# A change to a kernel

A Trainium2 kernel in raw Bass. Each change is traced through the code before it is run; then its result is given, and at the end why.

## The inputs

From the reference program:

~~~python
D_MODEL = 1024
BATCH = 1
SEQ = 1024
DEPTH = 1
N_META = 16
SSM_WIDTH = D_MODEL // 2
SSM_GROUP = 16
SSM_GROUPS = SSM_WIDTH // SSM_GROUP
SSM_STATE = 64
MLSTM_WIDTH = D_MODEL // 2
MLSTM_HEADS = 4
MLSTM_HEAD_DIM = MLSTM_WIDTH // MLSTM_HEADS
MLSTM_CHUNK = 64
QK_CONV = 4
FFN_DIM = 2816
FFN_CONV = 3
NORM_EPS = 1e-6
PAD_LOG_INPUT_GATE = -1e4
IN_WIDTHS = (SSM_WIDTH, MLSTM_WIDTH, MLSTM_WIDTH, MLSTM_WIDTH, MLSTM_WIDTH, MLSTM_HEADS, MLSTM_HEADS, D_MODEL, D_MODEL)
IN_SPLITS = tuple(int(s) for s in np.cumsum(IN_WIDTHS)[:-1])
N_IN = int(sum(IN_WIDTHS))
HEAD_DIM = 64
D_MIX = D_MODEL
RWKV_WIDTH = D_MIX // 2
ATTN_WIDTH = D_MIX - RWKV_WIDTH
RWKV_HEADS = RWKV_WIDTH // HEAD_DIM
ATTN_HEADS = ATTN_WIDTH // HEAD_DIM
W_LORA = max(32, int(round(1.8 * RWKV_WIDTH ** 0.5 / 32)) * 32)
A_LORA = max(32, int(round(1.8 * RWKV_WIDTH ** 0.5 / 32)) * 32)
G_LORA = max(32, int(round(0.6 * RWKV_WIDTH ** 0.8 / 32)) * 32)
ATTN_COLS = 3 * ATTN_WIDTH
def setup_inputs(seed=0):
    out = dict(first_inputs(seed))
    for name, value in second_inputs(seed + 1).items():
        if name != "x":
            out[name + "_2"] = value
    return out
def setup_inputs(seed=0):
    import zlib
    import numpy as np
    out = dict(_drawn_inputs(seed))
    spreads = {}
    factors = {}
    for name, (base, spread) in spreads.items():
        noise = np.random.default_rng([zlib.crc32(name.encode()), seed]).standard_normal(out[name].shape)
        drawn = base * np.exp(spread * noise) if base else spread * noise
        out[name] = jnp.asarray(drawn.astype(out[name].dtype))
    for name, factor in factors.items():
        out[name] = (out[name] * factor).astype(out[name].dtype)
    return out
~~~

## The kernel

This version passes the check below. Parts that the changes do not touch are left out, as marked.

~~~python
from contextlib import ExitStack
import numpy as np
import concourse.bass as bass
from concourse import mybir
F = mybir.dt.float32
R = mybir.dt.float32r
ALU = mybir.AluOpType
ACT = mybir.ActivationFunctionType
AX_X = mybir.AxisListType.X
MUL, ADD, SUB, MAX, MIN = ALU.mult, ALU.add, ALU.subtract, ALU.max, ALU.min
T1 = 1040
CH1 = [(0, 264), (264, 264), (528, 512)]
T2 = 1024
# ... lines 14 to 21 left out
TWO_PI_HI = 6.28125
TWO_PI_LO = 0.0019353071795864769
# ... lines 24 to 29 stand in the diff
    for name, n in (("g_mix_pre", 8), ("g_mix_post", 8), ("wqk", 32), ("bqk", 8), ("bgate", 1), ("g_head", 4),
                    ("ssm_d", 4), ("g_ffn_pre", 8), ("g_ffn_post", 8), ("fconv", 66), ("fcb", 22),
                    ("mix_norm", 8), ("smix", 14), ("w0", 4), ("a0", 4), ("k_k", 4), ("k_a", 4), ("r_k", 4),
# ... lines 33 to 38 left out
END = "end of all"
class Signal:
    def __init__(self, sem):
        self.sem, self.n, self.at, self.total = sem, 0, {}, 0
# ... lines 43 to 48 left out
class Issued:
    def __init__(self, ins):
        self.ins = ins
    def then_inc(self, sig, event=None, by=1):
        sig.n += by
        if event is not None and not sig.total:
            sig.at[event] = sig.n
        if self.ins is not None:
            self.ins.then_inc(sig.sem, by)
        return sig.n
class Lane:
    def __init__(self, eng):
        self.eng, self.seen, self.tile, self.bg, self.rate = eng, {}, 0, [], 1
        self.hold, self.u_done, self.fine, self.due = True, 0, 0, 0.0
    def wait_ge(self, sig, event):
        v = sig.value(event)
        if v > self.seen.get(sig, 0):
            self.seen[sig] = v
            if self.eng is not None:
                self.eng.wait_ge(sig.sem, v)
    def after(self, sig):
        self.wait_ge(sig, sig.n)
# ... lines 71 to 82 left out
    def drain(self):
        while self.bg:
            self.step()
    def mm(self, out, a, b, start, stop, skip=False):
        e = self.eng
        if e is None:
            return Issued(None)
        if skip:
            return Issued(e.matmul(out, a, b, start=start, stop=stop, skip_group_check=True))
        return Issued(e.matmul(out, a, b, start=start, stop=stop))
    def tp(self, out, src, ident):
        return Issued(self.eng and self.eng.transpose(out, src, ident))
    def act(self, out, src, func, bias=None, scale=None, acc=None):
        kw = {}
        if bias is not None:
            kw["bias"] = bias
        if scale is not None:
            kw["scale"] = scale
        if acc is not None:
            kw["accum_out"] = acc
        return Issued(self.eng and self.eng.activation(out, src, func, **kw))
# ... lines 104 to 114 left out
    def cp(self, out, src):
        return Issued(self.eng and self.eng.activation(out, src, ACT.Copy))
    def tt(self, out, a, b, op):
        return Issued(self.eng and self.eng.tensor_tensor(out, a, b, op))
# ... lines 119 to 130 left out
    def vcopy(self, out, src):
        return Issued(self.eng and self.eng.tensor_copy(out, src))
# ... lines 133 to 140 left out
    def dma(self, out, src):
        return Issued(self.eng and self.eng.dma_start(out, src))
# ... lines 143 to 146 left out
class Banks:
    def __init__(self, tensors):
        self.t, self.n, self.order, self.read, self.of = tensors, 0, {}, {}, {}
    def take(self, P, group):
        n, old = self.n, self.order.get(self.n - len(self.t))
        self.n += 1
        self.order[n], self.of[group] = group, self.t[n % len(self.t)]
        if old in self.read:
            P.wait_ge(*self.read[old])
        return self.of[group]
    def __getitem__(self, group):
        return self.of.get(group, self.t[0])
    def done(self, group, sig, event):
        self.read[group] = (sig, event)
class Kernel:
    pass
class Split:
    def __init__(self, hi, lo, border):
        self.h, self.l, self.border = hi, lo, border
    def cut(self, t, k, c0, cn):
        n = c0 >= self.border
        return t[n][:, k, c0 - n * self.border:c0 - n * self.border + cn]
    def hi(self, k, c0, cn):
        return self.cut(self.h, k, c0, cn)
    def lo(self, k, c0, cn):
        return self.cut(self.l, k, c0, cn)
# ... lines 173 to 179 left out
def load_weight(D, K, i):
    if i < len(K.plan):
        _, src, kt = K.plan[i]
# ... lines 183 to 185 left out
        D.dma(K.raws[i % 2][:, 0:kt * 128], src).then_inc(K.raw[i % 2], ("in", i), by=16)
def split_act(A, K, i):
    if i < len(K.plan):
        kt = K.plan[i][2]
# ... lines 190 to 192 left out
        A.cp(K.his[i % 3][:, 0:kt * 128], K.raws[i % 2][:, 0:kt * 128]).then_inc(K.w.act, ("hi", i))
# ... lines 194 to 199 left out
def next_tile(L, K, ahead):
    i = L.tile
    L.tile += 1
# ... lines 203 to 209 stand in the diff
    wh, wl = shape(K.his[i % 3]), shape(K.los[i % 3])
# ... lines 211 to 217 stand in the diff
            x, y = X.hi(k, c0, cn), X.lo(k, c0, cn)
            P.mm(b[:, 0:cn], wh[:, k, :], x, k == 0, False)
            P.mm(b[:, 0:cn], wh[:, k, :], y, False, False)
            op = P.mm(b[:, 0:cn], wl[:, k, :], x, False, k == kt - 1)
            if k < kt - 1 and turns_at(cn, k):
                P.slots(1)
        op.then_inc(S.pe, (name, m, c))
        K.used[i] = (S.pe, (name, m, c))
        P.slots(1)
        if not P.fine:
            P.tick()
# ... lines 229 to 232 left out
class Temps:
    def __init__(self, tiles):
        self.t, self.n, self.read = tiles, {}, {}
    def take(self, L, user, writer):
        n = self.n.get(L, 0)
        self.n[L] = n + 1
        old = self.read.get((n - len(self.t)))
        if writer and old:
            for sig, event in old:
                L.wait_ge(sig, event)
        return n, self.t[n % len(self.t)]
    def done(self, n, *events):
        self.read[n] = events
def normalise_dve(V, K, S, H, rs, c, c0, cn, gname, tmp):
    for k in range(8):
        n, b = tmp.take(V, k, True)
        V.stt(b[:, 0:cn], H[:, k, c0:c0 + cn], K.vec(gname, k), rs[:, c0:c0 + cn], MUL, MUL).then_inc(S.dve, ("y", c, k))
# ... lines 250 to 265 left out
def normalised(P, S):
    def ready(k, c):
# ... lines 268 to 276 left out
def splits_act(A, S, srcs, X, chunks, ready, phased=False):
# ... lines 278 to 284 left out
def splits_rest(L, S, mine, own, srcs, X, chunks, ready, phased=False):
# ... lines 286 to 304 left out
def pause(n):
    for _ in range(n):
        yield
def prenorm_pe(P, K):
    S = K.pn
# ... lines 310 to 318 left out
    S = K.pn
# ... lines 320 to 334 left out
    S = K.pn
    V.step(8 * K0)
    K.tmp1.n[V] = 24
# ... lines 338 to 344 left out
    K.tmp1.n[G] = 24
# ... lines 346 to 357 left out
    s.V = K.VX[:, 0:8 * NB].rearrange("p (r c) -> p r c", r=2)
    s.X = K.VX[:, :].rearrange("p (r q c) -> p r q c", r=2, q=4)
# ... lines 360 to 429 left out
    S, s = K.ssm, ssm_views(K)
# ... lines 431 to 478 left out
    S, s = K.ssm, ssm_views(K)
# ... lines 480 to 509 left out
    S, s = K.ssm, ssm_views(K)
# ... lines 511 to 643 left out
        X = s.X
# ... lines 645 to 660 left out
    S, s = K.ssm, ssm_views(K)
# ... lines 662 to 685 left out
def in1_pe(P, K):
    ready = normalised(P, K.pn)
# ... lines 688 to 692 left out
    S = K.in1
# ... lines 694 to 700 left out
        elif name in "qk":
# ... lines 702 to 729 left out
    S = K.in1
# ... lines 731 to 761 left out
def ya_ready(L, K):
    def ready(k):
# ... lines 764 to 766 left out
    for sig in (K.in1.pe, K.in1.act, K.in1.dve, K.ssm.pe, K.ssm.act, K.ssm.dve, K.ssm.pool, K.pn.pool, *K.s1):
        L.wait_ge(sig, END)
def glu_pe(P, K):
    def ready(k, c):
# ... lines 771 to 775 left out
    S = K.glu
# ... lines 777 to 789 left out
    S = K.glu
# ... lines 791 to 812 left out
    S, g = K.mg, gate_views(K)
# ... lines 814 to 825 left out
    S, g = K.mg, gate_views(K)
# ... lines 827 to 830 left out
    A.act(g.a, g.a, ACT.Exp, scale=-1.0).then_inc(S.act)
    A.after(S.act)
    A.act(g.a, g.a, ACT.Ln, bias=K.one[32:36, :]).then_inc(S.act, "ln")
# ... lines 834 to 836 left out
    A.act(g.B, g.B, ACT.Exp, scale=-1.0).then_inc(S.act, "exp")
# ... lines 838 to 847 left out
    S, g = K.mg, gate_views(K)
# ... lines 849 to 877 left out
    for sig in (K.glu.pe, K.glu.act, K.glu.dve, K.glu.pool):
        L.wait_ge(sig, END)
def in2_act(A, K):
    S = K.in2
# ... lines 882 to 905 left out
    S = K.ml
# ... lines 907 to 939 left out
    S = K.ml
    g = gate_views(K)
    for h in range(4):
        q, k, V = K.m_q[h % 2], K.m_k[h % 2], K.m_V
# ... lines 944 to 986 left out
    S = K.ml
# ... lines 988 to 1034 left out
    S = K.ml
# ... lines 1036 to 1101 left out
    S = K.ml
# ... lines 1103 to 1111 left out
    for sig in (K.in2.pe, K.in2.act, K.ml.pe, K.ml.act, K.ml.dve, K.ml.pool, *K.s2):
# ... lines 1113 to 1115 left out
def merge_pe(P, K):
    S = K.me
    def ready(part):
# ... lines 1119 to 1126 left out
    S = K.me
# ... lines 1128 to 1146 left out
    S = K.me
# ... lines 1148 to 1161 left out
    S = K.me
# ... lines 1163 to 1187 left out
    S = K.me
# ... lines 1189 to 1202 left out
    S = K.me
    for sig in (*K.s1, *K.s2):
# ... lines 1205 to 1214 left out
    for sig in (K.me.pe, K.me.act, K.me.dve, K.me.pool):
# ... lines 1216 to 1219 left out
        self.S, self.cols, self.H, self.X, self.acc, self.rs, self.sq, self.t = S, cols, H, X, acc, rs, sq, t
# ... lines 1221 to 1227 left out
    S, cn = N.S, N.cols[c][1]
    if m > 2:
        A.wait_ge(S.dve, ("acc", c, m - 2))
    for sig, event in source:
# ... lines 1232 to 1235 left out
    S, cn = N.S, N.cols[c][1]
# ... lines 1237 to 1242 left out
    for n, (o, on) in enumerate(N.pieces(c)):
# ... lines 1244 to 1247 left out
    for n, (o, on) in enumerate(N.pieces(c)):
# ... lines 1249 to 1260 left out
    S, cn = N.S, N.cols[c][1]
# ... lines 1262 to 1280 left out
    S, cn = N.S, N.cols[c][1]
# ... lines 1282 to 1304 left out
    S, cn = N.S, N.cols[c][1]
# ... lines 1306 to 1320 left out
    S, cn = N.S, N.cols[c][1]
# ... lines 1322 to 1326 left out
    S = N.S
# ... lines 1328 to 1334 left out
        G.dma(out(m, c), N.h(m, c)).then_inc(stored[m], event, by=16)
def half_pieces(c):
    return ([0, 1], CHN[0:2]) if c == 0 else ([2], CHN[2:3])
def out1_pe(P, K):
    S = K.n2
    def ready(k, c):
        P.wait_ge(K.me.act, ("X", k, 528 if c == 2 else 14))
        P.wait_ge(K.me.dve, ("X", k, 528 if c == 2 else 14))
    for c in HALVES:
        ids, cols = half_pieces(c)
# ... lines 1345 to 1348 left out
        P.fine = 1
def out1_act(A, K):
    S = K.n2
    me_over(A, K)
    for c in HALVES:
        ids, cols = half_pieces(c)
# ... lines 1355 to 1362 left out
        A.bg.append(joined_act(A, K, K.N2, c, lambda L, c=c: L.wait_ge(S.pe, ("wout", c))))
        A.fine = 1
def out1_dve(V, K):
    S = K.n2
    me_over(V, K)
    for c in HALVES:
        ids, cols = half_pieces(c)
# ... lines 1370 to 1374 left out
        V.fine = 1
# ... lines 1376 to 1411 left out
def ffn_pe(P, K, f, ready):
    S = f.S
    for kind, i, g, cs in ffn_items():
        f0, nf = FQ[g]
        if kind == "gu":
            ids, cols = [], []
            for c in cs:
                ids, cols = ids + f.gate[c][0], cols + f.gate[c][1]
# ... lines 1420 to 1422 left out
        for n, c in enumerate(cs):
            if n == 0:
# ... lines 1425 to 1429 left out
                wh, wl = shape(K.his[t % 3]), shape(K.los[t % 3])
# ... lines 1431 to 1446 left out
    S = f.S
# ... lines 1448 to 1499 left out
def ffn_dve(V, K, f, before):
    S = f.S
    d = S.dve
    before(V)
    for kind, i, g, cs in ffn_items():
# ... lines 1505 to 1534 left out
        for c in cs:
            V.slots(nf)
            if g or not f.copies:
# ... lines 1538 to 1544 left out
                V.tt(h, h, K.fg[f.name + "d", g, i, c][:, 0:cn], ADD).then_inc(d, ("d", g, i, c))
# ... lines 1546 to 1557 left out
    for sig in (K.n2.pe, K.n2.act, K.n2.dve, K.n2.pool):
        L.wait_ge(sig, END)
def f1_over(L, K):
    for sig in (K.f1.pe, K.f1.act, K.f1.dve):
# ... lines 1562 to 1565 left out
def join1_sp(D, K, c):
    for sig in K.hs:
# ... lines 1568 to 1573 left out
    for m in range(8):
        D.dma(K.n3x[c][m], K.h1[:, m, 16 + 512 * c:528 + 512 * c]).then_inc(K.hin[c][m], ("n3", c), by=16)
RKV = [(j, n) for j in range(4) for n in range(3)]
IN3 = [(c, name, i) for c in HALVES for name, count in (("wa2", 1), ("gd2", 1), ("rkv", 12), ("aqkv", 12)) for i in range(count)]
# ... lines 1578 to 1597 stand in the diff
WIDE3 = [(16, 512), (528, 512)]
def n3_over(L, K):
    for sig in (K.n3.act, K.n3.dve, K.n3.pool, K.n3.pe):
        L.wait_ge(sig, END)
def in3_act(A, K):
    S = K.in3
    f1_over(A, K)
    for G in K.pG:
# ... lines 1606 to 1683 stand in the diff
        V.stt(dst, dst, vec, G[0:rows, 1:513], MUL, ADD).then_inc(d, ("mix", n))
def in3_sp(D, K):
    S = K.in3
    f1_over(D, K)
    D.dma(K.prot[:, :, :], K.I["a_rot"]).then_inc(K.rotl, by=16)
    for t in IN3:
        c, name, i = t
        next_tile(D, K, load_weight)
        if t == EARLY:
# ... lines 1693 to 1709 stand in the diff
            D.wait_ge(S.dve, ("turned", c, i))
        elif name == "aqkv":
            D.wait_ge(S.act, ("aqkv", c, i))
        else:
# ... lines 1714 to 1722 stand in the diff
    return slice(64 * c, 64 * c + 64)
# ... lines 1724 to 1727 left out
        S = D.S
# ... lines 1729 to 1738 left out
        self.X, self.Xt, self.Y, self.Ln = self.At, self.r, self.lw, self.a
        self.FT, self.O, self.Rh, self.S0 = self.At, self.a, self.lw, S["S0"][:, :]
        self.yc, self.sq, self.rs = self.kk, self.bn, self.cum
def half_over(L, S, u, own):
    if u:
        for sig in (S.pe, S.act, S.dve, S.pool):
            if sig is not own:
                L.wait_ge(sig, ("end", u - 1))
# ... lines 1747 to 1759 stand in the diff
        yield from pause(Q1)
        b = D.ps.take(P, ("n2", u))
        P.wait_ge(S.dve, ("kk2", u))
        P.mm(b[:, 0:512], K.ones64, x.bn, True, True).then_inc(S.pe, ("n2", u))
# ... lines 1764 to 1769 left out
        P.mm(b[:, 0:512], K.ones64, x.bon, True, True).then_inc(S.pe, ("bon", u))
        yield
        def turned(name, src):
# ... lines 1773 to 1814 left out
        for lv in range(5):
# ... lines 1816 to 1821 left out
            by = D.ps.take(P, ("Xt", u, lv))
# ... lines 1823 to 1861 left out
        P.wait_ge(S.dve, ("S", u, 8 - hf))
        P.wait_ge(S.dve, ("R", u))
# ... lines 1864 to 1870 left out
        P.mm(b[:, 0:512], K.ones64, x.yc, True, True).then_inc(S.pe, ("mu", u))
        yield from pause(1 + Q4)
        b = D.ps.take(P, ("var", u))
        P.wait_ge(S.dve, ("sq", u))
        P.mm(b[:, 0:512], K.ones64, x.sq, True, True).then_inc(S.pe, ("var", u))
# ... lines 1876 to 1888 stand in the diff
            A.wait_ge(S.pe, (name, u))
            A.act(out, D.ps[name, u][:, 0:512], ACT.Sigmoid, bias=K.vec(vec, j)).then_inc(a, (name, u))
# ... lines 1891 to 1909 left out
        A.act(x.lw, x.cum, ACT.Exp, scale=-1.0).then_inc(a, ("e3", u))
# ... lines 1911 to 1913 left out
        A.act(D.pc[:, :], by64(x.cum)[:, :, 63], ACT.Exp).then_inc(a, ("e5", u))
        yield
        def turned(name, out):
            A.wait_ge(S.pe, (name, u))
            A.cp(out, by64(D.ps[name, u][:, 0:512])).then_inc(a, (name, u))
# ... lines 1919 to 1934 left out
        def keep(name, out, shape=by64):
            A.wait_ge(S.pe, (name, u))
            A.cp(out, shape(D.ps[name, u][:, 0:512])).then_inc(a, (name, u))
# ... lines 1938 to 1963 left out
def rwkv_dve(V, K, g):
    D, S = K.rw[g], K.rws[g]
    x = Half(D)
# ... lines 1967 to 1972 stand in the diff
        yield
# ... lines 1974 to 1976 left out
        V.ts(x.kk, x.k, K.vec("k_k", j), None, MUL).then_inc(d)
# ... lines 1978 to 1989 left out
        V.ts(x.a, x.a, -1.0, K.vec("k_a", j), ADD, MUL).then_inc(d)
# ... lines 1991 to 1993 left out
        V.stt(x.bon, x.r, K.vec("r_k", j), x.k2, MUL, MUL).then_inc(d, ("bon0", u))
# ... lines 1995 to 1999 left out
        V.wait_ge(K.rl.pool, END)
        V.wait_ge(d, ("bon0", u))
        V.scan(x.cum, K.reset[:, :], x.lw, 0.0, MUL, ADD).then_inc(d, ("cum", u))
# ... lines 2003 to 2059 left out
        V.tt(by64(x.FT), id3, D.pc[:, :].unsqueeze(2).broadcast_to([128, 8, 64]), MUL).then_inc(d)
# ... lines 2061 to 2066 left out
        V.wait_ge(S.pe, ("R", u))
        V.tt(by64(x.Rh), by64(ps["R", u][:, 0:512]), x.AR[:, :, 1, :], ADD).then_inc(d, ("R", u))
        ps.done(("R", u), d, ("R", u))
# ... lines 2070 to 2083 stand in the diff
        V.stt(x.yc, ps["mu", u][:, 0:512], -1.0 / 64, x.yc, MUL, ADD).then_inc(d, ("mu", u))
        ps.done(("mu", u), d, ("mu", u))
# ... lines 2086 to 2093 left out
        V.ts(x.yc, x.yc, K.vec("ln_w", j), K.vec("ln_b", j), MUL, ADD).then_inc(d)
        V.after(d)
        V.tt(x.yc, x.yc, x.bon, ADD).then_inc(d)
# ... lines 2097 to 2102 stand in the diff
def rwkv_pool(G, K, g):
    D, S = K.rw[g], K.rws[g]
# ... lines 2105 to 2110 stand in the diff
        yield
        yield
        G.wait_ge(S.act, ("e4", u))
        G.after(S.pool)
        G.tt(x.k2, x.k2, x.kk, MUL).then_inc(S.pool, ("tk2b", u))
        S.pool.at["end", u] = S.pool.n
        yield from pause(52)
# ... lines 2118 to 2131 stand in the diff
    D.dma(K.aq[:, :], K.attn[j]).then_inc(K.a_ld, by=16)
    D.dma(K.ak[:, :], K.attn[4 + j]).then_inc(K.a_ld, by=16)
    if j:
        D.wait_ge(S.pe, ("t", j - 1, 15))
# ... lines 2136 to 2152 stand in the diff
        P.wait_ge(K.a_ld, ("in", j))
        for c in (0, 4):
            b = ps.take(P, ("v", j, c))
# ... lines 2156 to 2159 left out
        def scores(u):
            i = u // 2
            chunks = [(c0, min(512, 128 * (i + 1) - c0)) for c0 in range(0, 128 * (i + 1), 512)]
# ... lines 2163 to 2200 left out
        for c in (0, 4):
            b = ps.take(P, ("y", j, c))
            for n in range(4):
                op = P.tp(b[:, 128 * n:128 * n + 128], K.HB[:, 4 + j, 128 * (c + n):128 * (c + n) + 128], K.ident)
            op.then_inc(S.pe, ("y", j, c))
        yield
# ... lines 2207 to 2213 stand in the diff
        for c in (0, 4):
            A.wait_ge(S.pe, ("v", j, c))
            A.cp(K.aVT[:, 128 * c:128 * c + 512], ps["v", j, c][:, :]).then_inc(a, ("VT", j))
# ... lines 2217 to 2219 left out
        def weights(u):
            i, h = UNITS[u]
            n = 128 * (i + 1)
            T = K.aA[(18 * j + 1 + u) % 2]
            col = slice(2 * i + h, 2 * i + h + 1)
            A.wait_ge(S.dve, ("m", j, u))
            A.act(T[:, 0:n], T[:, 0:n], ACT.Exp, bias=K.amx[:, col], scale=-1.0, acc=K.aden[:, col]).then_inc(a, ("e", j, u))
        def turned(u):
# ... lines 2228 to 2233 left out
            for c0 in range(0, i + 1, 4):
                cn = min(4, i + 1 - c0)
                A.wait_ge(S.pe, ("t", j, u, c0))
                A.cp(PT[:, 128 * c0:128 * (c0 + cn)], ps["t", j, u, c0][:, 0:128 * cn]).then_inc(a, ("p", j, u))
                ps.done(("t", j, u, c0), a, ("p", j, u))
        def values(u):
            i, h = UNITS[u]
            A.wait_ge(S.pe, ("w", j, u))
            A.cp(HO[:, i, h, :], ps["w", j, u][:, 0:64]).then_inc(a, ("o", j, u))
# ... lines 2243 to 2256 left out
        A.root(a, K.amx[:, :], K.amx[:, :], K.eps6, 1.0 / 64, ("sd", j))
        yield from pause(2 + Q5)
        yield
# ... lines 2260 to 2265 stand in the diff
        V.wait_ge(K.a_mask, END)
        for u in range(18):
            if u < 16:
                i, h = UNITS[u]
                n = 128 * (i + 1)
                T = K.aA[(18 * j + 1 + u) % 2]
# ... lines 2272 to 2292 left out
        V.recip(K.aden[:, :], K.aden[:, :]).then_inc(d)
        V.after(d)
        V.tt(O, O, bc(K.aden[:, :]), MUL).then_inc(d)
# ... lines 2296 to 2299 left out
        V.reduce(K.amx[:, :], OQ, ADD).then_inc(d, ("ss", j))
        V.wait_ge(S.act, ("sd", j))
        V.tt(O, O, bc(K.amx[:, :]), MUL).then_inc(d, ("norm", j))
        yield from pause(2 + Q5)
        V.wait_ge(S.pe, ("y", j, 4))
        for c in (0, 4):
            V.ts(K.HB[:, 4 + j, 128 * c:128 * c + 512], ps["y", j, c][:, :], K.vec("attn_g", j), None, MUL).then_inc(
# ... lines 2307 to 2309 left out
def in3_over(L, K):
    for sig in (K.in3.pe, K.in3.act, K.in3.dve, *K.pst):
        L.wait_ge(sig, END)
    for sig in K.hs:
        L.wait_ge(sig, ("h2", 1))
def braid(streams):
    late, step = streams[1], 0
    while streams:
        step += 1
        for s in list(streams):
            if s is late and step < LAG:
# ... lines 2321 to 2348 stand in the diff
            L.wait_ge(sig, END)
def plain_pe(P, K, N, c):
# ... lines 2351 to 2353 left out
def plain_act(A, K, N, c, free):
# ... lines 2355 to 2358 left out
    for k in range(8):
        A.wait_ge(N.S.dve, ("y", c, k))
        A.cp(N.X.hi(k, *N.cols[c]), N.t[k % 2][:, 0:512]).then_inc(N.S.act, ("hi", c, k))
# ... lines 2362 to 2367 left out
def out2_pe(P, K):
    S = K.n4
    heads_over(P, K)
    def ready(k, c):
# ... lines 2372 to 2378 left out
        P.fine = 1
def out2_act(A, K):
    S = K.n4
# ... lines 2382 to 2388 left out
        A.bg.append(plain_act(A, K, K.N5, c, lambda L, c=c: L.wait_ge(S.pe, ("wout2", c))))
        A.fine = 1
def out2_dve(V, K):
    S = K.n4
# ... lines 2393 to 2407 left out
        V.fine = 1
def out2_pool(G, K):
    S = K.n4
# ... lines 2411 to 2437 left out
def last_sp(D, K):
    for c, (c0, cn) in enumerate(CH2):
        for m in range(8):
            D.wait_ge(K.n6.dve, ("out", c, m))
            D.dma(K.out[:, m, c0:c0 + cn], K.HB[:, m, c0:c0 + cn]).then_inc(K.outs, by=16)
    D.wait_ge(K.outs, END)
    for m in range(8):
        D.wait_ge(K.hs[m], END)
def make_signals(K):
    for name in ("pn", "in1", "ssm", "glu", "mg", "in2", "ml", "me", "n2", "f1", "n3", "in3", "rl", "at", "n4", "n5", "f2", "n6"):
        K.stages[name] = Stage(K, name)
    t = K.stages
    K.pn, K.in1, K.ssm, K.glu, K.mg, K.in2, K.ml = [t[n] for n in ("pn", "in1", "ssm", "glu", "mg", "in2", "ml")]
    K.me, K.n2, K.f1, K.n3, K.in3, K.rl = [t[n] for n in ("me", "n2", "f1", "n3", "in3", "rl")]
    K.at, K.n4, K.n5, K.f2, K.n6 = [t[n] for n in ("at", "n4", "n5", "f2", "n6")]
    K.rws = [Stage(K, f"rw{g}") for g in range(2)]
    K.w, K.gt, K.c = Kernel(), Kernel(), Kernel()
    K.w.act, K.w.dve = K.named("w_act"), K.named("w_dve")
    K.gt.pe, K.gt.dve = K.named("gt_pe"), K.named("gt_dve")
    K.c.cst, K.c.vec, K.c.pool, K.c.dve = [K.named("c_" + n) for n in ("cst", "vec", "pool", "dve")]
    several = lambda name, n: [K.named(f"{name}{i}") for i in range(n)]
    K.raw, K.x, K.hs = several("w_raw", 2), several("x_in", 8), several("h_out", 8)
    K.hin = [several("h_inA", 8), several("h_inB", 8)]
    K.s1, K.s2, K.m_ld, K.mgl = several("s1_out", 2), several("s2_out", 2), several("qk_in", 2), several("mg_in", 3)
    K.pst = several("p_out", 4)
    K.gpad, K.ssm_ld, K.m_v, K.rotl = [K.named(n) for n in ("gpad", "ssm_in", "vo_in", "rot_in")]
    K.lora, K.a_mask, K.a_ld, K.outs = [K.named(n) for n in ("lora_in", "mask_in", "a_in", "outs")]
def make_memory(K, nc, cx):
    I = K.I
    dram = lambda name, n, T: [nc.dram_tensor(f"{name}{i}", [128, T], F).ap() for i in range(n)]
    K.mq, K.mo, K.rkv, K.attn = dram("mq", 12, T1), dram("mo", 20, T1), dram("rkv", 12, T2), dram("attn", 12, T2)
    K.h1, K.h2 = [nc.dram_tensor(f"h{i}", [128, 8, T], F).ap() for i, T in ((1, T1), (2, T2))]
    ps = [cx.enter_context(nc.psum_tensor(f"ps{i}", [128, 512], F)) for i in range(8)]
    K.fg, K.sb, K.atb = Banks(ps[0:4]), Banks(ps[4:8]), Banks(ps[4:8])
# ... lines 2472 to 2478 stand in the diff
    K.HB, vecs, cst, small = sb("HB", [128, 8, T1]), sb("vecs", [128, NV]), sb("cst", [128, 1224]), sb("small", [128, 8])
    K.vec = lambda name, i: vecs[:, VCOLS[name][0] + i:VCOLS[name][0] + i + 1]
    K.vecs, K.cst, K.small = vecs, cst, small
    K.ident, K.ones, K.ones64 = cst[:, 0:128], cst[:, 128:256], cst[:, 256:384]
    K.triu_neg, K.perm, K.mtri = cst[:, 384:512], cst[:, 512:640], cst[:, 640:768]
    K.levels = cst[:, 768:1216].rearrange("p (a x) -> p a x", x=64)
    K.mask64, K.mask16 = cst[:, 1216:1218], cst[:, 1218:1220]
    K.eps6, K.eps64, K.one, K.zero2 = small[:, 0:1], small[:, 1:2], small[:, 2:3], small[:, 4:6]
    K.raws = [sb(f"w_raw{i}", [128, 1024]) for i in range(2)]
    K.his = [sb(f"w_hi{i}", [128, 1024], R) for i in range(3)]
    K.los = [sb(f"w_lo{i}", [128, 1024], R) for i in range(3)]
# ... lines 2490 to 2496 stand in the diff
        K.UC, K.EC = ob("UC", [128, 9, 4]), ob("EC", [128, 9, 4])
        with ExitStack() as c1:
# ... lines 2499 to 2520 left out
        sb = scope(c4)
        K.YA, K.YB = [Whole(*[sb(f"y{n}_{h}", [128, 4, T1], R) for h in "hl"]) for n in "ab"]
        K.mgt = tiles(sb, "mg", 3, 512)
    def mixer(cx, tag):
        sb, f = scope(cx), Kernel()
        f.G, f.C = tiles(sb, "G" + tag, 4, 514), tiles(sb, "C" + tag, 4, 512)
# ... lines 2527 to 2549 left out
    place = lambda c, at, n: f.hf[1][:, at:at + n] if c == 0 else f.lf[1][:, at:at + n]
# ... lines 2551 to 2555 left out
    with ExitStack() as c8:
        sb = scope(c8)
        rows = lambda g, names, w: K.rw[g].S.update({n: sb(f"r{g}_{n}", [128, w]) for n in names})
        spare = lambda n: sb(f"spare{n}", [128, n])
# ... lines 2560 to 2585 stand in the diff
    f.name, f.S, f.X, f.cols, f.kind, f.vconv, f.vcb, f.copies = "ffn2", K.f2, K.X2, CH2, ACT.Silu, "fconv2", "fcb2", False
# ... lines 2587 to 2642 left out
def pool_program(G, K):
# ... lines 2644 to 2654 left out
    G.drain()
# ... lines 2656 to 2663 left out
def act_program(A, K):
    A.dma(K.cst[:, :], K.I["cst"]).then_inc(K.c.cst, by=16)
    A.dma(K.vecs[:, :], K.I["vecs"]).then_inc(K.c.vec, by=16)
# ... lines 2667 to 2671 left out
    A.wait_ge(K.c.vec, END)
# ... lines 2673 to 2675 left out
    A.drain()
# ... lines 2677 to 2683 left out
    A.drain()
    merge_act(A, K)
    out1_act(A, K)
    ffn_act(A, K, K.F1, lambda L: None)
    in3_act(A, K)
    A.drain()
    A.fine = 0
    heads_act(A, K)
    out2_act(A, K)
    ffn_act(A, K, K.F2, lambda L: None)
    A.drain()
def dve_program(V, K):
    V.bg.append(ssm_dve(V, K))
# ... lines 2697 to 2699 left out
    V.wait_ge(K.c.cst, END)
    V.wait_ge(K.c.vec, END)
# ... lines 2702 to 2704 left out
    V.drain()
# ... lines 2706 to 2710 left out
    V.vcopy(K.sel4[:, :, :], K.cst[0:4, 1220:1224].unsqueeze(2).broadcast_to([4, 4, 128])).then_inc(K.c.dve, "sel4")
# ... lines 2712 to 2715 left out
    V.drain()
    merge_dve(V, K)
    out1_dve(V, K)
    ffn_dve(V, K, K.F1, lambda L: None)
    in3_dve(V, K)
    V.drain()
    V.fine = 0
    heads_dve(V, K)
    out2_dve(V, K)
    ffn_dve(V, K, K.F2, lambda L: L.wait_ge(K.n4.dve, END))
    V.drain()
def pe_program(P, K):
    P.bg.append(ssm_pe(P, K))
    P.step()
    P.wait_ge(K.c.cst, END)
# ... lines 2731 to 2733 left out
    P.drain()
# ... lines 2735 to 2742 left out
    P.drain()
    P.rate = 1
    merge_pe(P, K)
    out1_pe(P, K)
    ffn_pe(P, K, K.F1, normalised(P, K.n2))
    in3_pe(P, K)
    P.drain()
    P.fine = 0
    heads_pe(P, K)
    out2_pe(P, K)
    ffn_pe(P, K, K.F2, normalised(P, K.n5))
    P.drain()
def build(nc, I, out):
    with ExitStack() as cx:
        K = Kernel()
        K.I, K.out, K.all, K.stages, K.used, K.plan = I, out, [], {}, {}, list(weight_plan(I))
        def signal(name):
            K.all.append(Signal(cx.enter_context(nc.semaphore("s_" + name))))
# ... lines 2761 to 2829 left out
def constants():
# ... lines 2831 to 2836 left out
    perm = np.zeros((128, 128), np.float32)
# ... lines 2838 to 2858 left out
    rot = np.zeros((128, 2, 1024), np.float32)
# ... lines 2860 to 2938 left out
def kernel(**inputs):
# ... lines 2940 to 2943 left out
    I = {n[3:]: nc.dram_tensor(n, a.shape, mybir.dt.from_np(a.dtype), kind="ExternalInput").ap()
# ... lines 2945 to 2950 left out
~~~

## The check

Each version is built for the chip and then run in the instruction-level simulator with its race detector on. The run must end, and the outputs must be finite and agree with the reference within bounds. A version can fail by a data race, a semaphore race, a deadlock, NaN or inf, wrong values, a read of memory that it has not written, or a refusal by the build. The simulator fills memory that was never written with NaN and refuses most reads of bytes that still belong to an earlier tile.

## Change 1, to the kernel above

~~~diff
--- before.py
+++ after.py
@@ -24,6 +24,7 @@
 SC = float(128 ** -0.5)
 LN_EXP = 6
 LAG, K0, RS, RM, NG, PRE, MID, POST, HN, Q1, Q2, Q3, Q4, Q5 = 20, 1, 3, 5, 4, 42, 18, 8, 8, 1, 1, 1, 1, 1
+BESIDE, BEG, ATT = 0.55, 6, 2
 VCOLS = {}
 def _vec_layout():
     at = 0
@@ -203,7 +204,7 @@
     if i and ahead is not None:
         ahead(L, K, i + (4 if ahead is load_weight else 2))
     return i
-def dense(P, K, S, name, m, kt, X, ready, chunks, ids=None):
+def dense(P, K, S, name, m, kt, X, ready, chunks, ids=None, ring=None):
     i = next_tile(P, K, None)
     assert K.plan[i][0] == name, (i, K.plan[i], name)
     shape = lambda t: t[:, 0:kt * 128].rearrange("p (k n) -> p k n", k=kt)
@@ -211,7 +212,7 @@
     P.wait_ge(K.w.act, ("hi", i))
     P.wait_ge(K.w.dve, ("lo", i))
     for c, (c0, cn) in zip(ids or range(len(chunks)), chunks):
-        b = K.fg.take(P, (name, m, c))
+        b = (ring or K.fg).take(P, (name, m, c))
         op = None
         for k in range(kt):
             ready(k, c)
@@ -1578,20 +1579,35 @@
 SPILL3 = {t: n for n, t in enumerate(t for t in IN3 if t[1] in ("rkv", "aqkv"))}
 SHIFT3 = {t: n for n, t in enumerate(t for t in IN3 if t[1] != "aqkv")}
 PLACE3 = {(t[1], t[2]): n for n, t in enumerate(t for t in IN3 if t[1] != "aqkv" and t[0] == 0)}
-EARLY, LATER = (1, "rkv", 6), (1, "aqkv", 8)
+EARLY, BEGIN = (0, "aqkv", 4), (1, "wa2", 0)
+def pairs3(K, c):
+    return K.pG2 if c else K.pG
+def spills3(K, c):
+    return K.pS2 if c else K.pS
+def banks3(K, c):
+    return K.fh if c else K.fg
+def turned3(K, c):
+    return K.sr if c else K.sb
+def lora_place(K, c, rows):
+    if c:
+        return K.HB[rows, 0 if rows.stop <= 64 else 2, 512:1024]
+    return K.HB[rows, 4 if rows.stop <= 64 else 5, 0:512]
 def turns(name, i):
-    return name == "aqkv" and i % 3 < 2
+    return name == "aqkv" and i >= 0 and i % 3 < 2
 def in3_pe(P, K):
     S = K.in3
     ready = normalised(P, K.n3)
     behind = None
     def rotate(c, i):
         n = SPILL3[c, "aqkv", i]
-        b = K.sb.take(P, ("rot", c, i))
+        b = turned3(K, c).take(P, ("rot", c, i))
         P.wait_ge(S.act, ("aqkv", c, i))
-        P.mm(b[:, 0:512], K.perm, K.pS[n % 4][:, :], True, True).then_inc(S.pe, ("rot", c, i))
+        P.mm(b[:, 0:512], K.perm, spills3(K, c)[n % 4], True, True).then_inc(S.pe, ("rot", c, i))
     for c, name, i in IN3:
-        dense(P, K, S, name, i, 8, K.X, ready, [WIDE3[c]], [c])
+        if (c, name, i) == BEGIN:
+            P.wait_ge(S.dve, ("rot", 0, 10))
+            heads_begin(P, K, rwkv_pe)
+        dense(P, K, S, name, i, 8, K.X, ready, [WIDE3[c]], [c], banks3(K, c))
         if behind:
             rotate(*behind)
         behind = (c, i) if turns(name, i) else None
@@ -1606,78 +1622,85 @@
         A.cp(G[:, 0:1], K.zero2[:, 0:1]).then_inc(S.act)
     for t in IN3:
         c, name, i = t
+        if t == BEGIN:
+            heads_begin(A, K, rwkv_act)
         next_tile(A, K, split_act)
         A.slots(8)
-        if t == EARLY:
-            n3_over(A, K)
-            A.cp(K.WA2[:, :], K.HB[0:64, 4, 0:T2]).then_inc(K.rl.act)
-            A.cp(K.GD2[:, :], K.HB[0:96, 5, 0:T2]).then_inc(K.rl.act)
+        ring = banks3(K, c)
         if name == "aqkv":
             n = SPILL3[t]
             A.wait_ge(K.pst[n % 4], ("out", n - 4))
             A.wait_ge(S.pe, (name, i, c))
-            s, b = K.pS[n % 4][:, :], K.fg[name, i, c][:, 0:512]
+            s, b = spills3(K, c)[n % 4], ring[name, i, c][:, 0:512]
             if i % 3 == 0:
                 A.act(s, b, ACT.Copy, scale=0.125).then_inc(S.act, ("aqkv", c, i))
             else:
                 A.cp(s, b).then_inc(S.act, ("aqkv", c, i))
-            K.fg.done((name, i, c), S.act, ("aqkv", c, i))
+            ring.done((name, i, c), S.act, ("aqkv", c, i))
             continue
         n, place = SHIFT3[t], PLACE3[name, i]
-        G = K.pG[n % 2]
+        G = pairs3(K, c)[n % 2]
         if n >= 2:
             A.wait_ge(S.dve, ("mix", n - 2))
         A.wait_ge(S.pe, (name, i, c))
-        A.cp(G[:, 1:513], K.fg[name, i, c][:, 0:512]).then_inc(S.act)
+        A.cp(G[:, 1:513], ring[name, i, c][:, 0:512]).then_inc(S.act)
         if c == 0:
-            A.cp(K.halo3[:, place:place + 1], K.fg[name, i, c][:, 511:512]).then_inc(S.act, (name, c, i))
+            A.cp(K.halo3[:, place:place + 1], ring[name, i, c][:, 511:512]).then_inc(S.act, (name, c, i))
         else:
             A.wait_ge(S.act, (name, 0, i))
             A.cp(G[:, 0:1], K.halo3[:, place:place + 1]).then_inc(S.act, (name, c, i))
-        K.fg.done((name, i, c), S.act, (name, c, i))
+        ring.done((name, i, c), S.act, (name, c, i))
         if name == "wa2":
             A.wait_ge(S.dve, ("mix", n))
-            A.act(K.HB[0:32, 4, 512 * c:512 * c + 512], K.HB[0:32, 4, 512 * c:512 * c + 512], ACT.Tanh).then_inc(S.act, "wa")
+            w = lora_place(K, c, slice(0, 32))
+            A.act(w, w, ACT.Tanh).then_inc(S.act, ("wa", c))
         if name == "gd2":
             A.wait_ge(S.dve, ("mix", n))
-            A.act(K.HB[0:96, 5, 512 * c:512 * c + 512], K.HB[0:96, 5, 512 * c:512 * c + 512], ACT.Sigmoid).then_inc(
-                S.act, "gd")
+            w = lora_place(K, c, slice(0, 96))
+            A.act(w, w, ACT.Sigmoid).then_inc(S.act, ("gd", c))
 def in3_dve(V, K):
     S = K.in3
     d = S.dve
     f1_over(V, K)
+    def rotate(c, i):
+        n = SPILL3[c, "aqkv", i]
+        s, rt, rot = spills3(K, c)[n % 4], K.prt[:, :], K.prot[:, :, 512 * c:512 * c + 512]
+        V.wait_ge(K.rotl, END)
+        V.wait_ge(S.pe, ("rot", c, i))
+        V.after(d)
+        V.tt(rt, turned3(K, c)["rot", c, i][:, 0:512], rot[:, 1, :], MUL).then_inc(d, ("rot", c, i))
+        turned3(K, c).done(("rot", c, i), d, ("rot", c, i))
+        V.tt(s, s, rot[:, 0, :], MUL).then_inc(d)
+        V.after(d)
+        V.tt(s, s, rt, ADD).then_inc(d, ("turned", c, i))
     for t in IN3:
         c, name, i = t
+        if t == BEGIN:
+            V.tt(K.ident2[:, :], K.ident[:, 0:64], K.ident[:, 64:128], ADD).then_inc(K.c.dve, "ident2")
+            heads_begin(V, K, rwkv_dve)
         next_tile(V, K, split_dve)
         V.slots(8)
-        if t == EARLY:
+        if c == 1 and i == 0 and name == "rkv":
             n3_over(V, K)
-            V.tt(K.ident2[:, :], K.ident[:, 0:64], K.ident[:, 64:128], ADD).then_inc(K.c.dve, "ident2")
+            for row in (6, 7):
+                V.wait_ge(K.hs[row], ("h2", 1))
         if name == "aqkv":
-            if turns(name, i):
-                n = SPILL3[t]
-                s, rt, rot = K.pS[n % 4][:, :], K.prt[:, :], K.prot[:, :, 512 * c:512 * c + 512]
-                V.wait_ge(K.rotl, END)
-                V.wait_ge(S.pe, ("rot", c, i))
-                V.after(d)
-                V.tt(rt, K.sb["rot", c, i][:, 0:512], rot[:, 1, :], MUL).then_inc(d, ("rot", c, i))
-                K.sb.done(("rot", c, i), d, ("rot", c, i))
-                V.tt(s, s, rot[:, 0, :], MUL).then_inc(d)
-                V.after(d)
-                V.tt(s, s, rt, ADD).then_inc(d, ("turned", c, i))
+            if turns("aqkv", i - 1):
+                rotate(c, i - 1)
             continue
         n = SHIFT3[t]
-        G = K.pG[n % 2]
+        G = pairs3(K, c)[n % 2]
         if name == "rkv":
             m = SPILL3[t]
             if m >= 4:
                 V.wait_ge(K.pst[m % 4], ("out", m - 4))
-            dst, rows, vec = K.pS[m % 4][:, :], 128, K.vec("smix", 4 * (i % 3) + i // 3)
+            dst, rows, vec = spills3(K, c)[m % 4], 128, K.vec("smix", 4 * (i % 3) + i // 3)
         else:
-            row, rows, at = (4, 64, 12) if name == "wa2" else (5, 96, 13)
-            V.wait_ge(K.hs[row], ("h2", c))
+            rows, at = (64, 12) if name == "wa2" else (96, 13)
+            for row in (0, 2, 4, 5):
+                V.wait_ge(K.hs[row], ("h2", c))
             V.wait_ge(K.n3.dve, ("y", c, 7))
-            dst, vec = K.HB[0:rows, row, 512 * c:512 * c + 512], K.vec("smix", at)[0:rows, :]
+            dst, vec = lora_place(K, c, slice(0, rows)), K.vec("smix", at)[0:rows, :]
         V.wait_ge(S.act, (name, c, i))
         V.tt(dst, G[0:rows, 0:512], G[0:rows, 1:513], SUB).then_inc(d)
         V.after(d)
@@ -1693,17 +1716,6 @@
             n3_over(D, K)
             D.dma(K.wl[:, :], K.I["lora_wa"]).then_inc(K.lora, by=16)
             D.dma(K.gl[:, :], K.I["lora_g"]).then_inc(K.lora, by=16)
-            D.dma(K.amask[:, :], K.I["a_mask"]).then_inc(K.a_mask, by=16)
-            for g in range(2):
-                for n in range(3):
-                    at = SPILL3[0, "rkv", 6 * g + n]
-                    D.wait_ge(K.pst[at % 4], ("out", at))
-                rwkv_load(D, K, g, 0)
-        if t == LATER:
-            for n in range(3):
-                at = SPILL3[1, "aqkv", n]
-                D.wait_ge(K.pst[at % 4], ("out", at))
-            attention_load(D, K, 0)
         if name == "rkv":
             D.wait_ge(S.dve, ("mix", SHIFT3[t]))
         elif turns(name, i):
@@ -1714,9 +1726,18 @@
             continue
         n = SPILL3[t]
         dst = (K.rkv if name == "rkv" else K.attn)[4 * (i % 3) + i // 3]
-        D.dma(dst[:, 512 * c:512 * c + 512], K.pS[n % 4][:, :]).then_inc(K.pst[n % 4], ("out", n), by=16)
+        D.dma(dst[:, 512 * c:512 * c + 512], spills3(K, c)[n % 4]).then_inc(K.pst[n % 4], ("out", n), by=16)
 def halves(g):
-    return [(2 * g, 0), (2 * g, 1), (2 * g + 1, 0), (2 * g + 1, 1)]
+    return [(2 * g, 0), (2 * g + 1, 0), (2 * g + 1, 1), (2 * g, 1)]
+def first_half_over(L, K):
+    n3_over(L, K)
+    for sig in K.hs:
+        L.wait_ge(sig, ("h2", 1))
+    L.wait_ge(K.in3.pe, ("aqkv", 11, 0))
+    L.wait_ge(K.in3.act, ("aqkv", 0, 11))
+    L.wait_ge(K.in3.dve, ("turned", 0, 10))
+    for n in range(20, 24):
+        L.wait_ge(K.pst[n % 4], ("out", n))
 def heads(h):
     return slice(64 * h, 64 * h + 64)
 def block(c):
@@ -1747,13 +1768,14 @@
 def rwkv_pe(P, K, g):
     D, S = K.rw[g], K.rws[g]
     x = Half(D)
+    yield from pause(BEG)
+    P.wait_ge(K.in3.act, ("aqkv", 0, 11))
     for u, (j, hf) in enumerate(halves(g)):
-        g0 = 512 * hf
         P.wait_ge(K.lora, END)
-        P.wait_ge(K.rl.act, END)
+        P.wait_ge(K.in3.act, ("wa", hf))
         for name, rows in (("lw", slice(0, 32)), ("a", slice(32, 64))):
             b = D.ps.take(P, (name, u))
-            P.mm(b[:, 0:512], K.wl[rows, 128 * j:128 * j + 128], K.WA2[rows, g0:g0 + 512], True, True).then_inc(
+            P.mm(b[:, 0:512], K.wl[rows, 128 * j:128 * j + 128], lora_place(K, hf, rows), True, True).then_inc(
                 S.pe, (name, u))
         yield
         yield
@@ -1876,13 +1898,16 @@
         yield
         yield from pause(1 + Q4)
         b = D.ps.take(P, ("g", u))
-        P.mm(b[:, 0:512], K.gl[0:96, 128 * j:128 * j + 128], K.GD2[0:96, g0:g0 + 512], True, True).then_inc(
+        P.wait_ge(K.in3.act, ("gd", hf))
+        P.mm(b[:, 0:512], K.gl[0:96, 128 * j:128 * j + 128], lora_place(K, hf, slice(0, 96)), True, True).then_inc(
             S.pe, ("g", u))
         S.pe.at["end", u] = S.pe.n
 def rwkv_act(A, K, g):
     D, S = K.rw[g], K.rws[g]
     x = Half(D)
     a = S.act
+    yield from pause(BEG)
+    first_half_over(A, K)
     for u, (j, hf) in enumerate(halves(g)):
         half_over(A, S, u, a)
         for name, out, vec in (("lw", x.lw, "w0"), ("a", x.a, "a0")):
@@ -1967,6 +1992,10 @@
     d, ps = S.dve, D.ps
     id3 = K.ident2[:, :].unsqueeze(1).broadcast_to([128, 8, 64])
     level = lambda n: K.levels[:, n, :].unsqueeze(1).broadcast_to([128, 8, 64])
+    a16 = lambda s: s.rearrange("p (a x) -> p a x", x=16)
+    yield from pause(BEG)
+    first_half_over(V, K)
+    V.wait_ge(K.c.dve, "ident2")
     for u, (j, hf) in enumerate(halves(g)):
         half_over(V, S, u, d)
         V.wait_ge(S.act, ("a", u))
@@ -2070,14 +2099,19 @@
         yield
         if hf == 0:
             V.mset(x.S0[:, 0:64], 0.0).then_inc(d, ("S", u, 0))
+        elif u == 2:
+            V.vcopy(x.S0[:, 0:64], x.S0[:, 512:576]).then_inc(d, ("S", u, 0))
         else:
-            V.vcopy(x.S0[:, 0:64], x.S0[:, 512:576]).then_inc(d, ("S", u, 0))
+            V.vcopy(a16(x.S0[:, 0:64]), D.kept).then_inc(d, ("S", u, 0))
         V.wait_ge(S.act, ("O", u))
         for c in range(8 - hf):
             V.wait_ge(S.pe, ("S", u, c))
             V.tt(x.S0[:, block(c + 1)], ps["S", u, c][:, 0:64], x.O[:, block(c)], ADD).then_inc(d, ("S", u, c + 1))
             ps.done(("S", u, c), d, ("S", u, c + 1))
             yield
+        if u == 0:
+            V.after(d)
+            V.vcopy(D.kept, a16(x.S0[:, 512:576])).then_inc(d)
         yield
         yield from pause(Q4)
         V.wait_ge(S.pe, ("mu", u))
@@ -2097,6 +2131,8 @@
         yield from pause(1 + Q4)
         V.after(d)
         V.wait_ge(S.pe, ("g", u))
+        if u == 3:
+            V.wait_ge(K.rws[1 - g].pe, ("g", 3) if g else ("a", 3))
         V.tt(K.HB[:, j, 512 * hf:512 * hf + 512], x.yc, ps["g", u][:, 0:512], MUL).then_inc(d, ("y", u))
         ps.done(("g", u), d, ("y", u))
         d.at["end", u] = d.n
@@ -2105,6 +2141,8 @@
     x = Half(D)
     for u, (j, hf) in enumerate(halves(g)):
         half_over(G, S, u, S.pool)
+        if u:
+            rwkv_load(G, K, g, u)
         yield from pause(7 + Q1 + Q2)
         G.wait_ge(S.act, ("e3", u))
         G.tt(x.ka, x.k2, x.lw, MUL).then_inc(S.pool, ("tka", u))
@@ -2118,14 +2156,10 @@
 def rwkv_load(D, K, g, u):
     T, (j, hf) = K.rw[g], halves(g)[u]
     for n in range(3):
+        at = SPILL3[hf, "rkv", 3 * j + n]
+        D.wait_ge(K.pst[at % 4], ("out", at))
+    for n in range(3):
         D.dma(T.in3[:, n, :], K.rkv[4 * n + j][:, 512 * hf:512 * hf + 512]).then_inc(T.ld, ("in", u), by=16)
-def rwkv_sp(D, K, g):
-    T, S = K.rw[g], K.rws[g]
-    for u in range(4):
-        half_over(D, S, u, None)
-        if u:
-            rwkv_load(D, K, g, u)
-        yield from pause(58)
 UNITS = [(i, h) for i in range(8) for h in range(2)]
 def attention_load(D, K, j):
     S = K.at
@@ -2136,17 +2170,16 @@
     D.dma(K.aA[(18 * j) % 2][:, :], K.attn[8 + j]).then_inc(K.a_ld, ("in", j), by=16)
 def attention_sp(D, K):
     S = K.at
+    in3_over(D, K)
+    D.dma(K.amask[:, :], K.I["a_mask"]).then_inc(K.a_mask, by=16)
     for j in range(4):
         if j:
             D.wait_ge(S.pe, ("w", j - 1, 15))
-            attention_load(D, K, j)
-        yield
-        yield
-        yield from pause(34)
-        yield from pause(2 + Q5)
-        yield
+        attention_load(D, K, j)
 def attention_pe(P, K):
     S, ps = K.at, K.atb
+    yield from pause(ATT)
+    in3_over(P, K)
     for j in range(4):
         yield
         V = K.aA[(18 * j) % 2]
@@ -2207,7 +2240,11 @@
 def attention_act(A, K):
     S, ps = K.at, K.atb
     a = S.act
+    yield from pause(ATT)
+    in3_over(A, K)
     for j in range(4):
+        for g in range(2 if j < 2 else 0):
+            A.wait_ge(K.rws[g].pe, ("g", 1) if j else ("a", 1))
         yield
         if j:
             A.wait_ge(S.pe, ("w", j - 1, 15))
@@ -2260,6 +2297,8 @@
 def attention_dve(V, K):
     S, ps = K.at, K.atb
     d = S.dve
+    yield from pause(ATT)
+    in3_over(V, K)
     for j in range(4):
         yield
         yield
@@ -2321,28 +2360,35 @@
                 continue
             if next(s, END) == END:
                 streams.remove(s)
+        yield
+def heads_begin(L, K, rwkv):
+    L.drain()
+    L.streams = [rwkv(L, K, 0), rwkv(L, K, 1)]
+    L.bg.append(braid(L.streams))
+    L.fine = BESIDE
+def heads_rest(L, attention):
+    L.streams.append(attention)
+    L.drain()
+    L.fine = 0
 def heads_pe(P, K):
-    in3_over(P, K)
-    braid([rwkv_pe(P, K, 0), rwkv_pe(P, K, 1), attention_pe(P, K)])
+    heads_rest(P, attention_pe(P, K))
 def heads_act(A, K):
-    in3_over(A, K)
-    braid([rwkv_act(A, K, 0), rwkv_act(A, K, 1), attention_act(A, K)])
+    heads_rest(A, attention_act(A, K))
 def heads_dve(V, K):
-    in3_over(V, K)
-    V.wait_ge(K.c.dve, "ident2")
-    braid([rwkv_dve(V, K, 0), rwkv_dve(V, K, 1), attention_dve(V, K)])
+    heads_rest(V, attention_dve(V, K))
 def heads_pool(G, K):
     S = K.rl.pool
     n3_over(G, K)
     G.mset(K.reset[:, :], 1.0).then_inc(S)
     G.after(S)
     G.mset(by64(K.reset[:, :])[:, :, 0:1], 0.0).then_inc(S)
-    in3_over(G, K)
-    streams = [rwkv_pool(G, K, 0), rwkv_pool(G, K, 1)]
-    braid(streams)
+    for g in range(2):
+        rwkv_load(G, K, g, 0)
+    first_half_over(G, K)
+    G.bg.append(braid([rwkv_pool(G, K, 0), rwkv_pool(G, K, 1)]))
+    G.drain()
 def heads_sp(D, K):
-    in3_over(D, K)
-    braid([rwkv_sp(D, K, 0), rwkv_sp(D, K, 1), attention_sp(D, K)])
+    attention_sp(D, K)
 def heads_over(L, K):
     for S in (*K.rws, K.at):
         for sig in (S.pe, S.act, S.dve, S.pool):
@@ -2472,7 +2518,8 @@
     K.rw = [Kernel(), Kernel()]
     for g in range(2):
         K.rw[g].ps, K.rw[g].ld = Banks(ps[2 * g:2 * g + 2]), K.named(f"rw{g}_in")
-    K.rings = [K.fg, K.sb, K.atb, K.rw[0].ps, K.rw[1].ps]
+    K.fh, K.sr = Banks(ps[4:6]), Banks(ps[6:8])
+    K.rings = [K.fg, K.sb, K.atb, K.fh, K.sr, K.rw[0].ps, K.rw[1].ps]
     def scope(cx):
         return lambda name, shape, t=F: cx.enter_context(nc.sbuf_tensor(name, shape, t))
     sb = scope(cx)
@@ -2490,7 +2537,9 @@
     tiles = lambda sb, name, n, width: [sb(f"{name}{i}", [128, width]) for i in range(n)]
     xs = ExitStack()
     sb = scope(xs)
-    K.X = Split([sb("XHA", [128, 8, 528], R), sb("XHB", [128, 8, 512], R)], [sb("XLA", [128, 8, 528], R), sb("XLB", [128, 8, 512], R)], 528)
+    XHA, XLA = [sb(n, [128, 8, 528], R) for n in ("XHA", "XLA")]
+    XHB, XLB = [sb(n, [128, 8, 512], R) for n in ("XHB", "XLB")]
+    K.X = Split([XHA, XHB], [XLA, XLB], 528)
     K.pn.X = K.X
     with ExitStack() as outer:
         ob = scope(outer)
@@ -2560,26 +2609,27 @@
         narrow, wide = ("t0", "t1", "t2", "t3", "t4", "bon", "Xa"), ("AR", "BK", "GB", "GK", "AM")
         for D in K.rw:
             D.S = {}
-        rows(0, narrow, 512)
         rows(0, wide, 1024)
-        rows(0, ("S0",), 576)
-        K.rw[0].pc = sb("r0_pc", [128, 8])
+        rows(0, narrow[0:4], 512)
+        for g, D in enumerate(K.rw):
+            rows(g, ("S0",), 576)
+            D.pc, D.kept = sb(f"r{g}_pc", [128, 8]), K.HB[:, 4 * g:4 * g + 4, 1024:1040]
+        K.amx, K.aden = sb("a_mx", [128, 16]), sb("a_den", [128, 16])
+        spare(80)
+        K.aq, A0, K.aVT, A1 = sb("a_q", [128, 1024]), sb("a_A0", [128, 1024]), sb("a_VT", [128, 1024]), sb("a_A1", [128, 1024])
+        K.aA, K.aPT = [A0, A1], tiles(sb, "a_PT", 2, 1024)
+        K.ak, K.amask = sb("a_k", [128, 1024]), sb("a_mask", [128, 1024])
         rows(1, wide, 1024)
-        rows(1, narrow[0:4], 512)
-        spare(184)
-        K.ident2 = sb("ident2", [128, 64])
-        K.WA2, K.GD2, K.wl, K.gl = sb("r_WA", [64, 1024]), sb("r_GD", [96, 1024]), sb("r_wl", [64, 512]), sb("r_gl", [96, 512])
-        K.reset, K.amask, K.ak = sb("r_reset", [128, 512]), sb("a_mask", [128, 1024]), sb("a_k", [128, 1024])
-        K.amx, K.aden = sb("a_mx", [128, 16]), sb("a_den", [128, 16])
-        spare(432)
+        rows(1, narrow[0:2], 512)
         for g, D in enumerate(K.rw):
             D.in3 = sb(f"r{g}_in", [128, 3, 512])
+        K.pG2 = tiles(sb, "p_G", 2, 513)
+        rows(0, narrow[4:7], 512)
+        rows(1, narrow[2:4], 512)
+        K.wl, K.gl, K.reset = sb("r_wl", [64, 512]), sb("r_gl", [96, 512]), sb("r_reset", [128, 512])
         rows(1, narrow[4:7], 512)
-        rows(1, ("S0",), 576)
-        K.rw[1].pc = sb("r1_pc", [128, 8])
-        spare(952)
-        K.aq, A0, K.aVT, A1 = sb("a_q", [128, 1024]), sb("a_A0", [128, 1024]), sb("a_VT", [128, 1024]), sb("a_A1", [128, 1024])
-        K.aA, K.aPT = [A0, A1], tiles(sb, "a_PT", 2, 1024)
+        K.pS2 = [K.HB[:, 6 + n // 2, 512 * (n % 2):512 * (n % 2) + 512] for n in range(4)]
+        K.ident2 = cst[:, 428:492]
     sb = scope(cx)
     K.X2 = Split([sb("X2HA", [128, 8, 512], R), sb("X2HB", [128, 8, 512], R)], [sb("X2LA", [128, 8, 512], R), sb("X2LB", [128, 8, 512], R)], 512)
     f = K.F2 = mixer(cx, "2")
~~~

### Trace

1. Hunks, in order.
- Constants `BESIDE, BEG, ATT`.
- `dense` gains `ring`.
- in3: second-half tables `pG2`, `pS2`, `fh` (ps4-5), `sr` (ps6-7); lora values stay in `K.HB`; DVE rotation is delayed one tile; `heads_begin` at `BEGIN`.
- SP: `wl`/`gl` load at (0,"aqkv",4); the mask, rwkv and attention loads leave in3.
- `halves` reordered; `first_half_over` added.
- rwkv: lora read from HB; `kept` state; a wait at u=3; loads issued by Pool.
- Attention: `in3_over` and `ATT` at the head; ACT waits on `rws`.
- `braid` becomes a generator; `heads_rest` added.
- Memory: X reordered, the c8 scope laid out anew, `ident2` inside `cst`.

2. Banks. First half: dense on fg (ps0-3), rotations on sb (ps4-7). Second half: dense on ps4-5, rotations on ps6-7, rwkv on ps0-1 and ps2-3. Is a first take of a new ring ordered after the old ring's readers? PE runs `P.wait_ge(S.dve, ("rot", 0, 10))` before any second-half dense; i=10 is the last turning tile (11%3=2), so every sb rotation read is over. For rwkv, `P.wait_ge(K.in3.act, ("aqkv", 0, 11))` covers all fg reads, which ACT makes in order. Attention on ps4-7 follows `in3_over`. The banks are ordered.

3. Does that PE wait close a cycle? `rotate(0,10)` is emitted on PE after the dense of tile 11. DVE emits its (0,10) rotation in tile 11's iteration through `if turns("aqkv", i - 1)`. Both precede BEGIN. At i=0, `turns` with -1 is false by `i >= 0`; the final i=11 handles 10. SP waits for `("turned", c, 10)` before tile 11's load step, but tile 13's weights, which DVE splits at tile 11, were requested at tile 9 (ahead by 4). No cycle.

4. State carry with g=0: u=0 (0,0), u=1 (1,0), u=2 (1,1), u=3 (0,1). u=0 and u=1 memset `S0[:,0:64]` and run c=0..7, the last write being block 8, columns 512:576. After u=0, `V.after(d)` then a copy into `D.kept`, shape [128,4,16] against `a16` [128,4,16]. u=2 takes 512:576 left by u=1, the same j. u=3 takes `kept`, saved from j=0. The values match the order. `kept` is HB columns 1024:1040; rwkv and attention outputs stop at 1024, and `first_half_over` puts `n3_over` and the h2 stores before it.

5. Lora places. Half 0: HB rows 4 and 5, columns 0:512; half 1: rows 0 and 2, columns 512:1024. `slice(32,64)` stops at 64, so it selects the wa row. The DVE mix waits `hs[row] ("h2", c)` for rows 0, 2, 4, 5 and `("y", c, 7)`. ACT applies Tanh or Sigmoid after `("mix", n)`, and PE waits `("wa", hf)` and `("gd", hf)`, so the untouched rows 32:64 are ordered through ACT. Matmul operands share partitions 0:32, 32:64 or 0:96.

6. Who overwrites them? u=3 of g=0 writes row 0, columns 512:1024: it needs both groups' `a` matmuls; its own is earlier and the other is `("a", 3)`. u=3 of g=1 writes row 2: it waits its own `("g", 3)` and g=0's `("g", 3)`. Attention j=0 fills row 4 and j=1 row 5; ACT first waits `("a", 1)` and `("g", 1)` of both groups, and DVE's and PE's work there consumes ACT results. Rows 6 and 7 hold `pS2` until `in3_over`.

7. Could those ACT waits be emitted ahead of the ACT work they need? ACT takes 26 tiles of 8 slots at 0.55, about 114 steps, before attention is appended. With roughly 58 steps a half (the removed SP pause), BEG 6 and LAG 20, the lagging group reaches `("a", 1)` near step 84 and `("g", 1)` near 142. Attention begins near 116, and with about 40 steps per j, j=1 near 156. The margin is thin but positive; the body of `slots` is left out.

8. Loads moved to Pool. `half_over(G, S, u, S.pool)` skips Pool's own end. Could the DMA overwrite bytes that Pool's last multiply still uses? That multiply writes `x.k2` at `tk2b`. Part of its consumers is left out, but the load waits for the PE, ACT and DVE ends of u-1; an end that needs k2 carries the ordering. The source wait is `("out", at)` with `at = SPILL3[hf,"rkv",3*j+n]`, matching destination `4*(i%3)+i//3`. The Trainium skill on DMA asks for the full completion count before a dependent DMA; each event counts 16, and ACT and DVE still hold n behind out n-4, so one store per semaphore is in flight.

9. Space. XHA+XLA = 33,792 bytes per partition. New c8 start: five wide 20,480, four narrow 8,192, two S0 4,608, two pc 64, amx and aden 128, spare 320: 33,792 exactly. Then eight attention tiles of 4,096 = 32,768 = XHB+XLB. So rwkv group 0 begins in X's first half, which `("aqkv", 11, 0)` releases, and attention tiles occupy the second half, untouched until `in3_over`. The loads of aq, ak, A0 and the mask all sit behind it on SP.

10. Beyond X lie r1's tiles other than `S0` and `pc`, r0's `t4`, `bon` and `Xa`, `r_in`, `pG2`, `wl`, `gl`, `reset`. The first-half tiles `pG`, `pS`, `prt`, `prot`, `halo3` are declared in left-out lines, so an overlap there cannot be decided. `wl`/`gl` follow `n3_over`; r1's compute tiles follow `first_half_over`, which includes stores 20..23. The first `pG2` write follows PE's (1,"wa2") dense, hence DVE's mixes and n3's X.

11. `ident2` = cst 428:492, inside `triu_neg` (384:512). It is written at BEGIN, and the printed later users are `perm`, `ident`, `ones64` and `levels`, outside that range. `V.wait_ge(K.c.dve, "ident2")` precedes its use in rwkv. The offset is 1,712 bytes, aligned for fp32.

12. `EARLY` at (0,"aqkv",4) makes SP wait for `n3_over` with weights requested to tile "aqkv" 8. n3's second half is background work stepped during the preceding 18 tiles; 144 DVE slots have passed. The stream lengths are left out; nothing printed shows a cycle.

13. `braid` holds the same list object, so `L.streams.append(attention)` joins it; `heads_begin` drains earlier background first, and `heads_rest` drains all. `attention_sp` no longer yields and is called plainly.

14. No printed line yields a fault. The riskiest new access is the u=3 write over half 1's lora values, closed by `V.wait_ge(K.rws[1 - g].pe, ("g", 3) if g else ("a", 3))`. Remaining doubt lies in the unseen layout past X and in emission margins. The forecast is a pass.

Verdict before the run: it passes the check (chance of passing: 72 in 100).

### Result

The version failed with a data race.

~~~text
RaceCondition: Single-core race (core 0)
WRITE(a_q) without proper synchronization with prior op WRITE(a_q) that updates s_a_in to 16, but this WRITE only waited on s_a_in >= 0. Both are SDMA packets (numbered per (queue, engine) ring, over the whole run, in the order their producers registered them): prior is packets on HWDGE queue of SP (qSPDynamicHW) engines 0,1,2,3,4,5,6,7,8,9,10,11,12,13,14,15 (#346 on engine 0); current is packets on HWDGE queue of SP (qSPDynamicHW) engines 0,1,2,3,4,5,6,7,8,9,10,11,12,13,14,15 (#349 on engine 0): same ring (engine 0), but no packet from #346 up to (not including) #349 carries DMB or WB, and a  [cut]
Prior Instruction I-985 :  SP DMACopy out=[dt.float32@a_q_set:[[1024, 128], [1, 1024]]] in=[dt.float32@attn0_set:[[1024, 128], [1, 1024]]] queue=qSPDynamicHW mode=Copy oob_is_err=True cce_op=AluOpType.bypass single_packet=False ant_dge_precooked=True  update:S[s_a_in]+=16
Current Instruction I-988 :  SP DMACopy out=[dt.float32@a_q_set:[[1024, 128], [1, 1024]]] in=[dt.float32@attn1_set:[[1024, 128], [1, 1024]]] queue=qSPDynamicHW mode=Copy oob_is_err=True cce_op=AluOpType.bypass single_packet=False ant_dge_precooked=True  update:S[s_a_in]+=16
~~~

## Trying a fix

The message names two loads of `K.aq` on SP, I-985 from `attn0` and I-988 from `attn1`, three packets apart (#346, #349). Between them stand only the `ak` and `aA` loads, so `D.wait_ge(S.pe, ("w", j - 1, 15))` for j=1 emitted no wait. `wait_ge` emits nothing for value 0; an unrecorded event likely yields 0. The event is unrecorded because attention never runs. `heads_begin` now puts the braid in `L.bg`, but `pe_program`, `act_program` and `dve_program` still call `drain()` straight after in3. That exhausts the braid; `heads_rest` then appends attention to a dead generator's list, with empty `bg`. The repair here keeps the braid alive until the append. Dropping the three drains does so; `heads_rest` drains later. A new wait on SP would leave attention missing.

~~~diff
--- before.py
+++ after.py
@@ -2737,5 +2737,4 @@
     ffn_act(A, K, K.F1, lambda L: None)
     in3_act(A, K)
-    A.drain()
     A.fine = 0
     heads_act(A, K)
@@ -2769,5 +2768,4 @@
     ffn_dve(V, K, K.F1, lambda L: None)
     in3_dve(V, K)
-    V.drain()
     V.fine = 0
     heads_dve(V, K)
@@ -2797,5 +2795,4 @@
     ffn_pe(P, K, K.F1, normalised(P, K.n2))
     in3_pe(P, K)
-    P.drain()
     P.fine = 0
     heads_pe(P, K)
~~~

The live braid now takes attention on all three engines, so `("w", 0, 15)` exists and SP waits for PE, which waited for `a_ld` at 48. What was hidden now runs: ACT's waits on `("a", 1)` and `("g", 1)`, with the latter near step 146 against attention's j=1 near 156, and attention's writes to rows of `K.HB`. A deadlock over that small margin, or a layout overlap in left-out lines, is the remaining risk. A pass is likelier than not. Chance of passing: 77 in 100.

The patched version passed the check.

The pass confirms that attention is emitted once the three drains go, and that the braid beside in3 meets no race or deadlock; the patched version was not run on a chip. The patch cures the fault, adds no wait and gives up no part of the change. The three drains were removed together, so no run shows each alone to be needed. That an unrecorded event yields 0 was inferred over the left-out `value`. The `fine = 0` lines left in the programs set, before the last drain, the value that `heads_rest` sets after it. The text before the run put `("g", 1)` near step 146; step 7 of the trace, counted from its own figures (20 + 6 + 2 × 58), gives 142. Both are estimates that rest on left-out lines.

## Why change 1 failed

The rule that decides the case is the code's own: `drain` steps until `bg` is empty, and `braid` ends once its list is empty, so a stream must be appended while the generator still lives. Before the change `heads_pe` called `braid` directly with `attention_pe` in its list, so the drain after in3 emptied only earlier background work. PE's `P.wait_ge(K.a_ld, ("in", j))` then came before its last event of that j, and SP's waits were real.

An added wait on `a_ld` alone would order the two writes but leave attention missing, so the check should then still fail (not run).

A chip is harmed: by the code, no attention output reaches `K.HB[:, 4 + j, ...]`. The Trainium skill's page "DMA: Bandwidth & Descriptors" also states that one queue does not order two DMAs' writes.

The trace in hindsight. Step 13 fails: "`braid` holds the same list object, so `L.streams.append(attention)` joins it". It assumed that the generator was still alive when `heads_rest` ran, and did not read the callers, whose drains are printed.

Step 7 repeats the assumption by placing attention's start near step 116 of a live braid; in the failing version the drain emits all the rwkv work first. Its margins apply to the patched version, whose pass shows no deadlock there. The closure in step 6 for attention's writes of rows 4 and 5 also supposes that attention runs. Step 14's "No printed line yields a fault" falls with step 13, and its remaining doubts lay elsewhere. Step 9 placed the `aq` and `ak` loads behind `in3_over` but did not trace the reload at j=1, whose guards are PE events of attention. The byte sums of step 9 recount correctly, as do the 26 tiles, 114 steps and 144 slots.

To carry over. When work is moved into a background generator that a later call extends, trace every drain between its creation and the append in the callers; a stream appended after exhaustion is silently lost, along with every event others wait on.
